# FFN hidden activations: transpose moved from TensorE to VectorE 32×32 blocks plus a DRAM round trip, with w_down rows repacked on the host

A Trainium2 kernel in Tile, reviewed for correctness before it was run.

## The reference

~~~python
import jax, jax.numpy as jnp
from jax import lax
import numpy as np
D_MODEL = 1024
BATCH = 1
SEQ = 256
DEPTH = 1
HEAD_DIM = 64
N_HEADS_DSA = (D_MODEL // 2) // HEAD_DIM
N_HEADS_MOBA = (D_MODEL // 2) // HEAD_DIM
W_DSA = N_HEADS_DSA * HEAD_DIM
W_MOBA = N_HEADS_MOBA * HEAD_DIM
N_IDX_HEADS = 4
IDX_DIM = 64
DSA_TOPK = 256
MOBA_BLOCK = 256
MOBA_TOPK = 3
D_FF = ((8 * D_MODEL // 3 + 255) // 256) * 256
D_PLE = 256
ROPE_THETA = 10000.0
EPS = 1e-6
DSA_Q_BLOCK = 128
MOBA_Q_BLOCK = 16
IN_SPLITS = (W_DSA, HEAD_DIM, HEAD_DIM, N_IDX_HEADS * IDX_DIM, IDX_DIM, N_IDX_HEADS,
             W_MOBA, W_MOBA, W_MOBA)
N_IN = sum(IN_SPLITS)
kernel_name = "hymba_dsa_moba_hybrid_layer"
def rmsnorm(x, g):
    xf = x.astype(jnp.float32)
    y = xf * lax.rsqrt(jnp.mean(xf * xf, axis=-1, keepdims=True) + EPS)
    return (y * g.astype(jnp.float32)).astype(x.dtype)
def layernorm(x, g):
    xf = x.astype(jnp.float32)
    mu = jnp.mean(xf, axis=-1, keepdims=True)
    var = jnp.mean(jnp.square(xf - mu), axis=-1, keepdims=True)
    return ((xf - mu) * lax.rsqrt(var + EPS) * g.astype(jnp.float32)).astype(x.dtype)
def rope(x, pos):
    half = x.shape[-1] // 2
    inv = ROPE_THETA ** (-jnp.arange(half, dtype=jnp.float32) / half)
    ang = pos.astype(jnp.float32)[:, None] * inv[None, :]
    cos = jnp.cos(ang)[:, None, :]
    sin = jnp.sin(ang)[:, None, :]
    x1 = x[..., :half].astype(jnp.float32)
    x2 = x[..., half:].astype(jnp.float32)
    return jnp.concatenate([x1 * cos - x2 * sin, x2 * cos + x1 * sin], axis=-1).astype(x.dtype)
def dsa_attention(q, k, v, q_idx, k_idx, w_idx):
    B, L, H, D = q.shape
    top = min(DSA_TOPK, L // 4)
    n_blocks = L // DSA_Q_BLOCK
    key_pos = jnp.arange(L)
    b_ix = jnp.arange(B)[:, None, None]
    w_s = w_idx.astype(jnp.float32) * (N_IDX_HEADS ** -0.5) * (IDX_DIM ** -0.5)
    scale = D ** -0.5
    def one_block(c):
        t0 = c * DSA_Q_BLOCK
        qb = lax.dynamic_slice_in_dim(q, t0, DSA_Q_BLOCK, axis=1)
        qib = lax.dynamic_slice_in_dim(q_idx, t0, DSA_Q_BLOCK, axis=1)
        wb = lax.dynamic_slice_in_dim(w_s, t0, DSA_Q_BLOCK, axis=1)
        qpos = t0 + jnp.arange(DSA_Q_BLOCK)
        causal = key_pos[None, :] <= qpos[:, None]
        rel = jax.nn.relu(jnp.einsum('bthd,bsd->bths', qib, k_idx).astype(jnp.float32))
        score = jnp.einsum('bth,bths->bts', wb, rel)
        score = jnp.where(causal[None], score, -jnp.inf)
        _, idx = lax.top_k(score, top)
        ks = k[b_ix, idx]
        vs = v[b_ix, idx]
        valid = idx <= qpos[None, :, None]
        logits = jnp.einsum('bthd,btkd->bthk', qb, ks).astype(jnp.float32) * scale
        logits = jnp.where(valid[:, :, None, :], logits, -jnp.inf)
        prob = jax.nn.softmax(logits, axis=-1).astype(v.dtype)
        return jnp.einsum('bthk,btkd->bthd', prob, vs)
    out = lax.map(one_block, jnp.arange(n_blocks))
    return out.transpose(1, 0, 2, 3, 4).reshape(B, L, H, D)
def moba_attention(q, k, v):
    B, L, H, D = q.shape
    nb = -(-L // MOBA_BLOCK)
    pad = nb * MOBA_BLOCK - L
    kp = jnp.pad(k, ((0, 0), (0, pad), (0, 0), (0, 0)))
    vp = jnp.pad(v, ((0, 0), (0, pad), (0, 0), (0, 0)))
    k_blk = kp.reshape(B, nb, MOBA_BLOCK, H, D).transpose(0, 3, 1, 2, 4)
    v_blk = vp.reshape(B, nb, MOBA_BLOCK, H, D).transpose(0, 3, 1, 2, 4)
    k_mean = jnp.mean(k_blk.astype(jnp.float32), axis=3)
    n_sel = min(MOBA_TOPK, nb - 1)
    b_ix = jnp.arange(B)[:, None, None, None]
    h_ix = jnp.arange(H)[None, None, :, None]
    blk_ids = jnp.arange(nb)
    own_off = jnp.arange(MOBA_BLOCK)
    scale = D ** -0.5
    n_chunks = L // MOBA_Q_BLOCK
    def one_chunk(c):
        t0 = c * MOBA_Q_BLOCK
        j = t0 // MOBA_BLOCK
        qb = lax.dynamic_slice_in_dim(q, t0, MOBA_Q_BLOCK, axis=1)
        qpos = t0 + jnp.arange(MOBA_Q_BLOCK)
        k_own = lax.dynamic_slice_in_dim(kp, j * MOBA_BLOCK, MOBA_BLOCK, axis=1)
        v_own = lax.dynamic_slice_in_dim(vp, j * MOBA_BLOCK, MOBA_BLOCK, axis=1)
        own_mask = (j * MOBA_BLOCK + own_off)[None, :] <= qpos[:, None]
        l_own = jnp.einsum('bthd,bshd->bths', qb, k_own).astype(jnp.float32) * scale
        l_own = jnp.where(own_mask[None, :, None, :], l_own, -jnp.inf)
        if n_sel == 0:
            prob = jax.nn.softmax(l_own, axis=-1).astype(v.dtype)
            return jnp.einsum('bths,bshd->bthd', prob, v_own)
        gate = jnp.einsum('bthd,bhnd->bthn', qb.astype(jnp.float32), k_mean)
        gate = jnp.where(blk_ids < j, gate, -jnp.inf)
        _, sel = lax.top_k(gate, n_sel)
        valid = sel < j
        k_sel = k_blk[b_ix, h_ix, sel]
        v_sel = v_blk[b_ix, h_ix, sel]
        l_past = jnp.einsum('bthd,bthnsd->bthns', qb, k_sel).astype(jnp.float32) * scale
        l_past = jnp.where(valid[..., None], l_past, -jnp.inf)
        l_past = l_past.reshape(B, MOBA_Q_BLOCK, H, n_sel * MOBA_BLOCK)
        prob = jax.nn.softmax(jnp.concatenate([l_past, l_own], axis=-1), axis=-1).astype(v.dtype)
        p_past = prob[..., :n_sel * MOBA_BLOCK]
        p_own = prob[..., n_sel * MOBA_BLOCK:]
        v_sel = v_sel.reshape(B, MOBA_Q_BLOCK, H, n_sel * MOBA_BLOCK, D)
        return (jnp.einsum('bthk,bthkd->bthd', p_past, v_sel)
                + jnp.einsum('bths,bshd->bthd', p_own, v_own))
    out = lax.map(one_chunk, jnp.arange(n_chunks))
    return out.transpose(1, 0, 2, 3, 4).reshape(B, L, H, D)
def setup_inputs(seed: int = 0) -> dict:
    key = jax.random.key(seed)
    ks = jax.random.split(key, 16)
    f32 = jnp.float32
    nrm = lambda k, shape, fan_in: jax.random.normal(k, shape, f32) * (fan_in ** -0.5)
    gain = lambda k, n: 1.0 + 0.02 * jax.random.normal(k, (DEPTH, n), f32)
    return {
        "x": jax.random.normal(ks[0], (BATCH, SEQ, D_MODEL), f32),
        "p": jax.random.normal(ks[1], (DEPTH, BATCH, SEQ, D_PLE), f32),
        "g_attn": gain(ks[2], D_MODEL),
        "w_in": nrm(ks[3], (DEPTH, D_MODEL, N_IN), D_MODEL),
        "g_idx_k": gain(ks[4], IDX_DIM),
        "w_out": nrm(ks[5], (DEPTH, W_DSA + W_MOBA, D_MODEL), W_DSA + W_MOBA),
        "g_ffn": gain(ks[6], D_MODEL),
        "w_gate": nrm(ks[7], (DEPTH, D_MODEL, D_FF), D_MODEL),
        "w_up": nrm(ks[8], (DEPTH, D_MODEL, D_FF), D_MODEL),
        "w_down": nrm(ks[9], (DEPTH, D_FF, D_MODEL), D_FF),
        "g_ple": gain(ks[10], D_MODEL),
        "w_ple_gate": nrm(ks[11], (DEPTH, D_MODEL, D_MODEL), D_MODEL),
        "w_ple_proj": nrm(ks[12], (DEPTH, D_PLE, D_MODEL), D_PLE),
        "g_final": 1.0 + 0.02 * jax.random.normal(ks[13], (D_MODEL,), f32),
    }
def reference(x, p, g_attn, w_in, g_idx_k, w_out, g_ffn, w_gate, w_up, w_down,
              g_ple, w_ple_gate, w_ple_proj, g_final):
    B, L, _ = x.shape
    pos = jnp.arange(L)
    offs = [int(o) for o in np.cumsum(IN_SPLITS)[:-1]]
    h = x
    for i in range(DEPTH):
        a = rmsnorm(h, g_attn[i])
        proj = a @ w_in[i]
        qa, ka, va, qi, ki, wi, qb, kb, vb = jnp.split(proj, offs, axis=-1)
        qa = rope(qa.reshape(B, L, N_HEADS_DSA, HEAD_DIM), pos)
        ka = rope(ka.reshape(B, L, 1, HEAD_DIM), pos)[:, :, 0]
        qi = rope(qi.reshape(B, L, N_IDX_HEADS, IDX_DIM), pos)
        ki = rope(layernorm(ki, g_idx_k[i]).reshape(B, L, 1, IDX_DIM), pos)[:, :, 0]
        qb = rope(qb.reshape(B, L, N_HEADS_MOBA, HEAD_DIM), pos)
        kb = rope(kb.reshape(B, L, N_HEADS_MOBA, HEAD_DIM), pos)
        vb = vb.reshape(B, L, N_HEADS_MOBA, HEAD_DIM)
        y_a = dsa_attention(qa, ka, va, qi, ki, wi).reshape(B, L, W_DSA)
        y_b = moba_attention(qb, kb, vb).reshape(B, L, W_MOBA)
        h = h + jnp.concatenate([y_a, y_b], axis=-1) @ w_out[i]
        f = rmsnorm(h, g_ffn[i])
        h = h + (jax.nn.silu(f @ w_gate[i]) * (f @ w_up[i])) @ w_down[i]
        u = rmsnorm(h, g_ple[i])
        h = h + jax.nn.sigmoid(u @ w_ple_gate[i]) * (p[i] @ w_ple_proj[i])
    return rmsnorm(h, g_final)
_drawn_inputs = setup_inputs
def setup_inputs(seed=0):
    import zlib
    import numpy as np
    out = dict(_drawn_inputs(seed))
    spreads = {}
    factors = {'g_attn': 2.886, 'g_idx_k': 4.099, 'g_ffn': 4.084, 'g_ple': 8.0, 'g_final': 2.734}
    for name, (base, spread) in spreads.items():
        noise = np.random.default_rng([zlib.crc32(name.encode()), seed]).standard_normal(out[name].shape)
        drawn = base * np.exp(spread * noise) if base else spread * noise
        out[name] = __import__('jax').numpy.asarray(drawn.astype(out[name].dtype))
    for name, factor in factors.items():
        out[name] = (out[name] * factor).astype(out[name].dtype)
    return out
~~~

## The kernel before

This version passed the check below.

~~~python
from contextlib import ExitStack
import concourse.bass as bass
import concourse.tile as tile
from concourse import mybir
from concourse.masks import make_identity
from concourse._compat import with_exitstack
F32 = mybir.dt.float32
F32R = mybir.dt.float32r
BF16 = mybir.dt.bfloat16
I32 = mybir.dt.int32
AF = mybir.ActivationFunctionType
ALU = mybir.AluOpType
AX = mybir.AxisListType
P = 128
D = 1024
KD = D // P
NT = 2
DFF = 2816
KF = DFF // P
NQ = 512
EPS = 1e-6
BIG = 1e30
NEG = -3.0e38
SENT = -3.3e38
TOPK = 64
LOOK = 3
WARM = 33
NS = 2
W0 = 452
AW = 1 + 256 + W0
URG = 100
IN_GROUPS = [(512, 964), (964, 1476), (1476, 1988), (1988, 2500), (0, 512)]
FF_BLOCKS = [(b * NQ, min(NQ, DFF - b * NQ)) for b in range((DFF + NQ - 1) // NQ)]
def _chunks():
    out = []
    order = [(1, k, 1) for k in range(NS)] + [(1, k, 2) for k in range(NS, KD, 2)]
    order += [(g, k, 4) for g in range(2, 5) for k in (0, 4)]
    out += [(f"g{g}", k, nk, IN_GROUPS[g][1] - IN_GROUPS[g][0], "w_in", IN_GROUPS[g][0]) for g, k, nk in order]
    out.append(("pp", 0, 2, D, "w_ple_proj", 0))
    out += [("wo", k0, 2, D, "w_out", 0) for k0 in (4, 6, 0, 2)]
    for b, (f0, fw) in enumerate(FF_BLOCKS):
        if 2 * fw > NQ:
            out += [(f"f{b}_{j}", k0, 4, fw, w, f0) for j, w in enumerate(("w_gate", "w_up")) for k0 in (0, 4)]
        else:
            out += [(f"f{b}_0", k0, 4, 2 * fw, ("w_gate", "w_up"), f0) for k0 in (0, 4)]
    out += [("wd", k0, 2, D, "w_down", 0) for k0 in range(0, KF, 2)]
    out += [(f"pg{c}", k0, 4, NQ, "w_ple_gate", c * NQ) for c in range(2) for k0 in (0, 4)]
    return out
CHUNKS = _chunks()
@with_exitstack
def layer_kernel(
    ctx: ExitStack,
    tc: tile.TileContext,
    xa: bass.AP,
    x: bass.AP,
    pT: bass.AP,
    w: bass.AP,
    g_k: bass.AP,
    g_ffn: bass.AP,
    g_ple: bass.AP,
    g_fin: bass.AP,
    cs: bass.AP,
    out: bass.AP,
):
    nc = tc.nc
    ctx.enter_context(tc.manual_schedule(engines={mybir.EngineType.PE}))
    cst = ctx.enter_context(tc.tile_pool(name="cst", bufs=1))
    wp = ctx.enter_context(tc.tile_pool(name="wp", bufs=3))
    act = ctx.enter_context(tc.tile_pool(name="act", bufs=1))
    sm = ctx.enter_context(tc.tile_pool(name="sm", bufs=2))
    ps_acc = ctx.enter_context(tc.tile_pool(name="ps_acc", bufs=4, space=bass.MemoryType.PSUM))
    ps_aux = ctx.enter_context(tc.tile_pool(name="ps_aux", bufs=4, space=bass.MemoryType.PSUM))
    def acc(name):
        return ps_acc.tile([P, NQ], F32, tag="acc", name=name)
    def aux(name):
        return ps_aux.tile([P, NQ], F32, tag="aux", name=name)
    chunks, off = [], 0
    for kind, k0, nk, width, _, _ in CHUNKS:
        n = P * nk * width
        chunks.append((kind, k0, w[off : off + n].rearrange("(p n) -> p n", p=P), nk, width))
        off += n
    index = {(c[0], c[1]): i for i, c in enumerate(chunks)}
    ready = {}
    state = {"hi": 0, "lo": 0}
    tiles = {}
    def load(upto):
        while state["hi"] <= min(upto, len(chunks) - 1):
            i = state["hi"]
            kind, k0, src, nk, cw = chunks[i]
            n = nk * cw
            if nk == 1:
                raw = a2.tile([P, n], F32, tag="pr", name=f"raw{i}", bufs=4)
            elif kind == "g1":
                if k0 < 6:
                    if k0 == 2:
                        state["g1"] = act.tile([P, 2048], F32, tag="yH", name="raw_g1")
                    raw = state["g1"][:, (k0 - 2) // 2 * n : (k0 // 2) * n]
                else:
                    raw = act.tile([P, n], F32, tag="yL", name=f"raw{i}")
            else:
                raw = wp.tile([P, 2048], F32, tag="raw", name=f"raw{i}")
            nc.sync.dma_start(raw[:, :n], src)
            if i == len(chunks) - 1:
                hi = state["ff"].tile([P, 2048], F32R, tag="hidH", name=f"hi{i}", bufs=1)
            elif nk == 1:
                hi = a2.tile([P, n], F32R, tag="rt2", name=f"hi{i}")
            elif kind == "g1":
                hi = at.tile([P, n], F32R, tag={2: "qbT", 4: "kbT", 6: "vb"}[k0], name=f"hi{i}")
            else:
                hi = wp.tile([P, 2048], F32R, tag="hi", name=f"hi{i}")
            step = cw * max(1, min(nk, 1024 // cw))
            for o in range(0, n, step):
                nc.scalar.copy(hi[:, o : o + step], raw[:, o : o + step])
            tiles[i] = (raw, hi)
            state["hi"] += 1
    def split(upto):
        load(upto)
        while state["lo"] <= min(upto, len(chunks) - 1):
            i = state["lo"]
            kind, k0, src, nk, cw = chunks[i]
            n = nk * cw
            raw, hi = tiles.pop(i)
            if i == len(chunks) - 1:
                lo = state["ff"].tile([P, 2048], F32R, tag="hidL", name=f"lo{i}", bufs=1)
            elif nk == 1:
                lo = a2.tile([P, n], F32R, tag="r0", name=f"lo{i}")
            elif kind == "g1":
                if k0 < 6:
                    if k0 == 2:
                        state["g1l"] = act.tile([P, 2048], F32R, tag="pp", name="lo_g1")
                    lo = state["g1l"][:, (k0 - 2) // 2 * n : (k0 // 2) * n]
                else:
                    lo = at.tile([P, n], F32R, tag="idxT", name=f"lo{i}")
            else:
                lo = wp.tile([P, 2048], F32R, tag="lo", name=f"lo{i}")
            step = cw * max(1, min(nk, 1024 // cw))
            for o in range(0, n, step):
                e = o + step
                nc.vector.tensor_tensor(
                    lo[:, o:e], raw[:, o:e], hi[:, o:e].bitcast(F32), op=ALU.subtract
                )
            ready[i] = (
                hi[:, :n].rearrange("p (k w) -> p k w", k=nk),
                lo[:, :n].rearrange("p (k w) -> p k w", k=nk),
            )
            state["lo"] += 1
    def need(kind, k0):
        i = index[(kind, k0)]
        load(i + LOOK)
        ahead = (1 if k0 == 0 else 2) if kind in ("g2", "g3", "g4") else 0
        split(i + ahead)
        return ready[i]
    def mm3(ps, aH, aL, wH, wL, start, stop):
        nc.tensor.matmul(ps, aH, wH, start=start, stop=False)
        nc.tensor.matmul(ps, aH, wL, start=False, stop=False)
        nc.tensor.matmul(ps, aL, wH, start=False, stop=stop)
    def urgent():
        return tc.high_priority(offset=URG)
    def tsl(t):
        return slice(t * P, (t + 1) * P)
    def rsqrt(m, n, name):
        y = sm.tile([P, n], F32, tag=f"rs_y{n}", name=f"{name}_y", bufs=6)
        i = sm.tile([P, n], I32, tag=f"rs_i{n}", name=f"{name}_i")
        a = sm.tile([P, n], F32, tag=f"rs_a{n}", name=f"{name}_a")
        h = sm.tile([P, n], F32, tag=f"rs_h{n}", name=f"{name}_h")
        nc.vector.tensor_scalar(i, m.bitcast(I32), 1, None, op0=ALU.arith_shift_right)
        nc.vector.tensor_scalar(y.bitcast(I32), i, -1.0, float(0x5F3759DF), op0=ALU.mult, op1=ALU.add)
        nc.vector.tensor_scalar(h, m, -0.5, None, op0=ALU.mult)
        for _ in range(3):
            if n == 1:
                nc.vector.scalar_tensor_tensor(a, y, h, y, op0=ALU.mult, op1=ALU.mult)
            else:
                nc.vector.tensor_tensor(a, y, y, op=ALU.mult)
                nc.vector.tensor_tensor(a, a, h, op=ALU.mult)
            nc.vector.scalar_tensor_tensor(y, a, 1.5, y, op0=ALU.add, op1=ALU.mult)
        return y
    actx = ExitStack()
    at = actx.enter_context(tc.tile_pool(name="at", bufs=1))
    a2 = actx.enter_context(tc.tile_pool(name="a2", bufs=2))
    wz = wp.tile([P, P], BF16, tag="pTr", name="wz", bufs=1)
    nc.vector.memset(wz, 0.0)
    wps = aux("warm")
    for i in range(WARM):
        nc.tensor.matmul(wps[:, :P], wz, wz, start=i == 0, stop=i == WARM - 1)
    XH = act.tile([P, KD, 256], F32R, tag="XH", name="XH")
    XL = act.tile([P, KD, 256], F32R, tag="XL", name="XL")
    g0 = {}
    pair = {}
    def load_a(k):
        if k < NS:
            raw = a2.tile([P, AW], F32, tag="pT", name=f"a{k}", bufs=2)
            hi = a2.tile([P, W0], F32R, tag="lg", name=f"ahi{k}")
            lo = a2.tile([P, W0], F32R, tag="rel", name=f"alo{k}")
        else:
            if k % 2 == 0:
                pair["raw"] = wp.tile([P, 2048], F32, tag="raw", name=f"a{k}")
                pair["hi"] = wp.tile([P, 2048], F32R, tag="hi", name=f"ahi{k}")
                pair["lo"] = wp.tile([P, 2048], F32R, tag="lo", name=f"alo{k}")
            j = k % 2
            raw = pair["raw"][:, j * AW : (j + 1) * AW]
            hi = pair["hi"][:, j * W0 : (j + 1) * W0]
            lo = pair["lo"][:, j * W0 : (j + 1) * W0]
        nc.sync.dma_start(raw, xa[k * P * AW : (k + 1) * P * AW].rearrange("(p n) -> p n", p=P))
        gain, xk, wk = raw[:, 0:1], raw[:, 1:257], raw[:, 257:AW]
        nc.scalar.activation(XH[:, k, :], xk, AF.Copy, scale=gain)
        if k == 0:
            nc.vector.tensor_copy(hi, wk)
        else:
            nc.scalar.copy(hi, wk)
        nc.vector.scalar_tensor_tensor(
            XL[:, k, :], xk, gain, XH[:, k, :].bitcast(F32), op0=ALU.mult, op1=ALU.subtract
        )
        nc.vector.tensor_tensor(lo, wk, hi.bitcast(F32), op=ALU.subtract)
        g0[k] = (hi, lo)
    for k in range(KD):
        load_a(k)
        if k < NS:
            split(k)
    split(NS + 2)
    load(NS + 3)
    h = act.tile([P, NT, D], F32, tag="h", name="h")
    nc.sync.dma_start(h, x)
    cst_cs = cst.tile([P, NT, P], F32, tag="cs", name="cst_cs")
    nc.sync.dma_start(cst_cs, cs)
    gk = cst.tile([P, 64], F32, tag="gk", name="gk")
    nc.sync.dma_start(gk, g_k.partition_broadcast(P))
    mm = sm.tile([P, 2 * NT], F32, tag="mm", name="mm")
    m_x = mm[:, 0:NT]
    ssx = sm.tile([P, NT], F32, tag="ssx", name="ssx")
    for t in range(NT):
        junk = wp.tile([P, D], BF16, tag="pTr", name=f"junk{t}", bufs=1)
        nc.scalar.activation(junk, h[:, t, :], AF.Square, accum_out=ssx[:, t : t + 1])
    load(NS + 5)
    ident = cst.tile([P, P], F32, tag="ident", name="ident")
    make_identity(nc, ident)
    ones = cst.tile([P, 1], F32, tag="ones", name="ones")
    nc.gpsimd.memset(ones, 1.0)
    with actx:
        cadd = at.tile([P, 256], F32, tag="cadd", name="cadd")
        init = at.tile([P, 256], F32, tag="init", name="init")
        for tl, fill in ((cadd, BIG), (init, NEG)):
            nc.gpsimd.memset(tl, 0.0)
            nc.gpsimd.affine_select(
                out=tl[:, P:256], in_=tl[:, P:256], pattern=[[-1, P]], compare_op=ALU.is_ge,
                fill=fill, base=0, channel_multiplier=1,
            )
        kcs = at.tile([P, NT, P], F32, tag="kcs", name="kcs")
        qcs = at.tile([P, NT, P], F32, tag="qcs", name="qcs")
        yH = act.tile([P, KD, 256], F32R, tag="yH", name="yH")
        yL = act.tile([P, KD, 256], F32R, tag="yL", name="yL")
        idxT = at.tile([P, 4, 256], F32, tag="idxT", name="idxT")
        qbT = at.tile([P, 4, 256], F32, tag="qbT", name="qbT")
        kbT = at.tile([P, 4, 256], F32, tag="kbT", name="kbT")
        r0b = at.tile([P, NT, 8, 64], F32, tag="qaT", name="r0b")
        va = at.tile([P, NT, 64], F32, tag="va", name="va")
        vb = at.tile([P, NT, NQ], F32, tag="vb", name="vb")
        w4 = at.tile([P, NT, 4], F32, tag="w4", name="w4")
        dmask = at.tile([P, NT, 256], F32, tag="dmask", name="dmask")
        plan = {}
        def tick(*key):
            for f in plan.pop(key, ()):
                f()
        def piece(g, pss, k, ts):
            if g == 0:
                (wH, wL), r = g0[k], slice(None)
            else:
                c0 = max(c[1] for c in chunks if c[0] == f"g{g}" and c[1] <= k)
                wH, wL = need(f"g{g}", c0)
                wH, wL = wH[:, k - c0, :], wL[:, k - c0, :]
            width = wH.shape[1]
            for n, (aT, wT) in enumerate(((XH, wH), (XL, wH), (XH, wL)) if len(ts) > 1 and k else ((XH, wH), (XH, wL), (XL, wH))):
                for t in ts:
                    nc.tensor.matmul(
                        pss[t][:, :width], aT[:, k, tsl(t)], wT,
                        start=k == 0 and n == 0, stop=k == KD - 1 and n == 2,
                    )
        def group(g, pss, first=0):
            for i in range(first, KD):
                for k in (i - i % 2, i - i % 2 + 1):
                    piece(g, pss, k, (i % 2,))
                tick(f"g{g}", i)
        def rope(dst, src, tab, nh, name):
            t2 = a2.tile([P, 8, 64], F32, tag="rt2", name=f"{name}_t2")
            nc.vector.tensor_tensor(dst, src, tab[:, 0:64].unsqueeze(1).to_broadcast([P, nh, 64]), op=ALU.mult)
            nc.vector.tensor_tensor(
                t2[:, :nh, 0:32], src[:, :, 32:64], tab[:, 64:96].unsqueeze(1).to_broadcast([P, nh, 32]), op=ALU.mult
            )
            nc.vector.tensor_tensor(
                t2[:, :nh, 32:64], src[:, :, 0:32], tab[:, 96:128].unsqueeze(1).to_broadcast([P, nh, 32]), op=ALU.mult
            )
            nc.vector.tensor_tensor(dst, dst, t2[:, :nh, :], op=ALU.add)
        r0s = {}
        rxk = {}
        def norm_g0(pss):
            mv = sm.tile([P, NT, 2], F32, tag="mv", name="mv", bufs=1)
            for t in range(NT):
                st = sm.tile([P, 6], F32, tag="st", name=f"st{t}")
                nc.vector.bn_stats(st, pss[t][:, 384:448])
                nc.vector.bn_aggr(mv[:, t, :], st)
            nc.vector.tensor_scalar(m_x, ssx, 1.0 / D, EPS, op0=ALU.mult, op1=ALU.add)
            nc.vector.scalar_tensor_tensor(mm[:, NT : 2 * NT], m_x, EPS, mv[:, :, 1], op0=ALU.mult, op1=ALU.add)
            rr = rsqrt(mm, 2 * NT, "rx")
            rx, sk = rr[:, 0:NT], rr[:, NT : 2 * NT]
            rq = sm.tile([P, NT], F32, tag="rq", name="rq", bufs=1)
            nc.vector.tensor_scalar(rq, rx, -0.125, None, op0=ALU.mult)
            rxk["rx"] = rx
            for t in range(NT):
                nc.vector.tensor_scalar(kcs[:, t, :], cst_cs[:, t, :], rx[:, t : t + 1], None, op0=ALU.mult)
            for t in range(NT):
                nc.gpsimd.tensor_scalar(qcs[:, t, :], cst_cs[:, t, :], rq[:, t : t + 1], None, op0=ALU.mult)
            state["sk"] = mv, sk
        def evac_g0(pss):
            rx, (mv, sk) = rxk["rx"], state["sk"]
            for t in range(NT):
                nc.scalar.activation(va[:, t, :], pss[t][:, 64:128], AF.Copy, scale=rx[:, t : t + 1])
                nc.vector.tensor_scalar(
                    w4[:, t, :], pss[t][:, 448:452], rx[:, t : t + 1], 0.0625, op0=ALU.mult, op1=ALU.mult
                )
            for t in range(NT):
                r0 = r0b[:, t, :, :]
                kn = sm.tile([P, 64], F32, tag="kn", name=f"kn{t}")
                nc.vector.tensor_scalar(
                    kn, pss[t][:, 384:448], mv[:, t, 0:1], sk[:, t : t + 1], op0=ALU.subtract, op1=ALU.mult
                )
                nc.vector.tensor_tensor(kn, kn, gk, op=ALU.mult)
                rope(r0[:, 6:8, :], kn.unsqueeze(1).to_broadcast([P, 2, 64]), cst_cs[:, t, :], 2, f"ki{t}")
                rope(r0[:, 0:6, :], pss[t][:, 0:384].rearrange("p (h d) -> p h d", d=64), kcs[:, t, :], 6, f"r0{t}")
                nc.vector.tensor_copy(r0[:, 1, :], r0[:, 0, :])
                r0s[t] = r0
        def transpose4(src, dstT, t, name):
            pt = aux(name)
            for b in range(4):
                nc.tensor.transpose(pt[:, b * P : (b + 1) * P], src[:, b * P : (b + 1) * P], ident)
            with urgent():
                nc.scalar.copy(dstT[:, :, tsl(t)], pt.rearrange("p (b n) -> p b n", b=4))
        def tp_idx(t):
            transpose4(r0s[t].rearrange("p h d -> p (h d)"), idxT, t, f"tidx{t}")
        ropes = {}
        def evac_rope(g, pss, tabs, name):
            for t in range(NT):
                r = a2.tile([P, 8, 64], F32, tag="r0", name=f"{name}{t}")
                rope(r, pss[t].rearrange("p (h d) -> p h d", d=64), tabs[:, t, :], 8, f"{name}{t}")
                ropes[(g, t)] = r
        def tp_rope(g, t, dstT):
            transpose4(ropes[(g, t)].rearrange("p h d -> p (h d)"), dstT, t, f"tr{g}{t}")
        scores = {}
        def qk_idx(t):
            n = (t + 1) * P
            s = scores[t] = a2.tile([P, 256], F32, tag="score", name=f"score{t}")
            off = 256 - n
            rels = []
            for e in range(2):
                ps = aux(f"qki{t}_{e}")
                r = slice(64 * e, 64 * e + 64)
                for i in range(2):
                    nc.tensor.matmul(
                        ps[:, i * n : (i + 1) * n], idxT[r, 1 + i, tsl(t)], idxT[r, 3, 0:n], start=True, stop=True
                    )
                rel = a2.tile([P, NQ], F32, tag="rel", name=f"rel{t}_{e}")
                nc.scalar.activation(rel[:, : 2 * n], ps[:, : 2 * n], AF.Relu)
                rels.append(rel)
            for hd in range(4):
                i = hd // 2
                prev = init[:, off:256] if hd == 0 else s[:, :n]
                nc.vector.scalar_tensor_tensor(
                    s[:, :n], rels[hd % 2][:, i * n : (i + 1) * n], w4[:, t, hd : hd + 1], prev, op0=ALU.mult, op1=ALU.add
                )
        def topk(t):
            n = (t + 1) * P
            off = 256 - n
            s = scores[t]
            m8 = sm.tile([P, 8], F32, tag="m8", name=f"m8_{t}")
            for _ in range(TOPK // 8):
                nc.vector.max(m8, s[:, :n])
                nc.vector.match_replace(s[:, :n], m8, s[:, :n], SENT)
            nc.vector.tensor_scalar(dmask[:, t, :n], s[:, :n], -3.2e38, BIG, op0=ALU.is_gt, op1=ALU.mult)
            nc.vector.tensor_tensor(dmask[:, t, :n], dmask[:, t, :n], cadd[:, off:256], op=ALU.max)
        class Unit:
            def __init__(self, kind, t, h0):
                self.kind, self.t, self.h0 = kind, t, h0
                self.n = (t + 1) * P
                self.nb = NQ // self.n
                self.name = f"{kind}{t}{h0}"
            def qk(self):
                t, n, nb = self.t, self.n, self.nb
                nh = 2 * nb
                pss = [aux(f"qk_{self.name}{e}") for e in range(2)]
                for i in range(nb):
                    for e in range(2):
                        r = slice(64 * e, 64 * e + 64)
                        pair = self.h0 // 2 + i
                        if self.kind == "a":
                            q, k = qaT[r, pair, tsl(t)], idxT[r, 0, 0:n]
                        else:
                            q, k = qbT[r, pair, tsl(t)], kbT[r, pair, 0:n]
                        nc.tensor.matmul(pss[e][:, i * n : (i + 1) * n], q, k, start=True, stop=True)
                mask = dmask[:, t, :n] if self.kind == "a" else cadd[:, 256 - n : 256]
                self.pr = []
                mn = sm.tile([P, 8], F32, tag="mn", name=f"mn_{self.name}", bufs=3)
                su = sm.tile([P, 8], F32, tag="su", name=f"su_{self.name}", bufs=3)
                rc = sm.tile([P, 8], F32, tag="rc", name=f"rc_{self.name}", bufs=3)
                for e in range(2):
                    ps = pss[e]
                    lg = a2.tile([P, NQ], F32, tag="lg", name=f"lg_{self.name}{e}")
                    pr = a2.tile([P, NQ], F32, tag="pr", name=f"pr_{self.name}{e}", bufs=4)
                    for i in range(nb):
                        sl = slice(i * n, (i + 1) * n)
                        j = e * nb + i
                        nc.vector.tensor_tensor_reduce(
                            lg[:, sl], ps[:, sl], mask, 1.0, 3.0e38, ALU.add, ALU.min, mn[:, j : j + 1]
                        )
                    for i in range(nb):
                        sl = slice(i * n, (i + 1) * n)
                        j = e * nb + i
                        nc.scalar.activation(
                            pr[:, sl], lg[:, sl], AF.Exp, bias=mn[:, j : j + 1], scale=-1.0, accum_out=su[:, j : j + 1]
                        )
                    je = slice(e * nb, (e + 1) * nb)
                    nc.vector.reciprocal(rc[:, je], su[:, je])
                    p3 = pr.rearrange("p (i n) -> p i n", i=nb)
                    nc.vector.tensor_tensor(p3, p3, rc[:, je].unsqueeze(2).to_broadcast([P, nb, n]), op=ALU.mult)
                    self.pr.append(pr)
                self.pT = a2.tile([P, 2, NQ], F32, tag="pT", name=f"pT_{self.name}", bufs=2)
            def tp(self, e):
                pt = aux(f"pt_{self.name}{e}")
                for b in range(4):
                    nc.tensor.transpose(pt[:, b * P : (b + 1) * P], self.pr[e][:, b * P : (b + 1) * P], ident)
                with urgent():
                    nc.scalar.copy(self.pT[:, e, :], pt)
            def pv(self):
                t, nb = self.t, self.nb
                ns = t + 1
                pv = aux(f"pv_{self.name}")
                for i in range(nb):
                    for s in range(ns):
                        for e in range(2):
                            hd = self.h0 + 2 * i + e
                            v = va[:, s, :] if self.kind == "a" else vb[:, s, hd * 64 : (hd + 1) * 64]
                            b = i * ns + s
                            nc.tensor.matmul(
                                pv[64 * e : 64 * e + 64, i * P : (i + 1) * P],
                                v, self.pT[:, e, b * P : (b + 1) * P], start=s == 0, stop=s == ns - 1,
                            )
                k0 = (0 if self.kind == "a" else 4) + self.h0 // 2
                src = pv[:, : nb * P].rearrange("p (k n) -> p k n", k=nb)
                with urgent():
                    nc.scalar.copy(yH[:, k0 : k0 + nb, tsl(t)], src)
                    nc.vector.tensor_tensor(
                        yL[:, k0 : k0 + nb, tsl(t)], src, yH[:, k0 : k0 + nb, tsl(t)].bitcast(F32), op=ALU.subtract
                    )
        B = [Unit("b", t, h0) for t, h0 in ((0, 0), (1, 0), (1, 4))]
        A = [Unit("a", t, h0) for t, h0 in ((0, 0), (1, 0), (1, 4))]
        def at_tick(key, *fs):
            plan.setdefault(key, []).extend(fs)
        def tp(u, e):
            return lambda: u.tp(e)
        at_tick(("g3", 2), lambda: tp_rope(1, 0, qbT))
        at_tick(("g3", 3), lambda: tp_rope(1, 1, qbT))
        at_tick(("g3", 4), lambda: tp_idx(0))
        at_tick(("g3", 5), lambda: tp_idx(1))
        at_tick(("g3", 7), lambda: qk_idx(0))
        at_tick(("g4", 0), lambda: qk_idx(1), lambda: tp_rope(2, 0, kbT))
        at_tick(("g4", 1), lambda: tp_rope(2, 1, kbT))
        at_tick(("g4", 2), B[0].qk)
        at_tick(("g4", 3), B[1].qk)
        at_tick(("g4", 5), tp(B[0], 0))
        at_tick(("g4", 6), tp(B[0], 1))
        at_tick(("g4", 6), B[2].qk)
        at_tick(("g4", 7), B[0].pv, lambda: topk(0))
        at_tick(("pp", 0), tp(B[1], 0))
        at_tick(("pp", 0), lambda: topk(1))
        at_tick(("pp", 1), tp(B[1], 1))
        at_tick(("pp", 2), tp(B[2], 0))
        at_tick(("pp", 3), B[1].pv, tp(B[2], 1), lambda: tp_rope(4, 0, qaT))
        at_tick(("wb", 0), A[0].qk, lambda: tp_rope(4, 1, qaT))
        at_tick(("wb", 1), B[2].pv)
        at_tick(("wb", 2), A[1].qk)
        at_tick(("wb", 3), tp(A[0], 0))
        at_tick(("wb", 4), tp(A[0], 1))
        at_tick(("wb", 5), A[0].pv, A[2].qk)
        at_tick(("wb", 6), tp(A[1], 0))
        at_tick(("wb", 7), tp(A[1], 1))
        at_tick(("wa", 0), A[1].pv, tp(A[2], 0))
        at_tick(("wa", 1), tp(A[2], 1))
        at_tick(("wa", 2), A[2].pv)
        p0 = [aux(f"g0_{t}") for t in range(NT)]
        p1 = [acc(f"g1_{t}") for t in range(NT)]
        for k in range(KD):
            piece(0, p0, k, range(NT))
            if k < NS:
                piece(1, p1, k, range(NT))
        split(NS + 3)
        norm_g0(p0)
        split(NS + 4)
        group(1, p1, NS)
        rx = rxk["rx"]
        evac_rope(1, p1, qcs, "qb")
        split(NS + 5)
        evac_g0(p0)
        p2 = [acc(f"g2_{t}") for t in range(NT)]
        group(2, p2)
        evac_rope(2, p2, kcs, "kb")
        p3 = [acc(f"g3_{t}") for t in range(NT)]
        group(3, p3)
        for t in range(NT):
            nc.scalar.activation(vb[:, t, :], p3[t], AF.Copy, scale=rx[:, t : t + 1])
        p4 = [acc(f"g4_{t}") for t in range(NT)]
        qaT = at.tile([P, 4, 256], F32, tag="qaT", name="qaT")
        group(4, p4)
        evac_rope(4, p4, qcs, "qa")
        pp = act.tile([P, NT, D], F32, tag="pp", name="pp")
        pTr = wp.tile([P, 512], F32, tag="pTr", name="pTr", bufs=1)
        pTH = wp.tile([P, 2, 256], F32R, tag="pTH", name="pTH", bufs=1)
        pTL = wp.tile([P, 2, 256], F32R, tag="pTL", name="pTL", bufs=1)
        nc.sync.dma_start(pTr, pT)
        nc.scalar.copy(pTH.rearrange("p k n -> p (k n)"), pTr)
        nc.vector.tensor_tensor(
            pTL.rearrange("p k n -> p (k n)"), pTr, pTH.rearrange("p k n -> p (k n)").bitcast(F32), op=ALU.subtract
        )
        for t in range(NT):
            for c in range(2):
                ps = acc(f"pp{t}{c}")
                wH, wL = need("pp", 0)
                cc = slice(c * NQ, (c + 1) * NQ)
                for k in range(2):
                    mm3(ps, pTH[:, k, tsl(t)], pTL[:, k, tsl(t)], wH[:, k, cc], wL[:, k, cc], k == 0, k == 1)
                nc.scalar.copy(pp[:, t, cc], ps)
                tick("pp", 2 * t + c)
        po = {(t, c): acc(f"wo{t}{c}") for t in range(NT) for c in range(2)}
        def wo_mms(kk, t, c):
            wH, wL = need("wo", kk - kk % 2)
            cc = slice(c * NQ, (c + 1) * NQ)
            mm3(po[(t, c)], yH[:, kk, tsl(t)], yL[:, kk, tsl(t)], wH[:, kk % 2, cc], wL[:, kk % 2, cc], kk == 4, kk == 3)
        for t in range(NT):
            for kk in (4, 5, 6, 7):
                for c in range(2):
                    wo_mms(kk, t, c)
                tick("wb", 4 * t + kk - 4)
        i = 0
        for c in range(2):
            for kk in range(4):
                wo_mms(kk, 0, c)
                if kk % 2:
                    tick("wa", i)
                    i += 1
    gB = {}
    for nm, g in (("ffn", g_ffn), ("ple", g_ple), ("fin", g_fin)):
        gB[nm] = act.tile([P, D], F32, tag="gB", name=f"gB{nm}", bufs=2)
        nc.sync.dma_start(gB[nm], g.partition_broadcast(P))
    ff = state["ff"] = ctx.enter_context(tc.tile_pool(name="ff", bufs=2))
    hgs = {}
    def pre(t, c, g, ps):
        cc = slice(c * NQ, (c + 1) * NQ)
        with urgent():
            nc.vector.tensor_tensor(h[:, t, cc], h[:, t, cc], ps, op=ALU.add)
        hg = act.tile([P, NQ], F32, tag="hg", name=f"hg_{g}{t}{c}", bufs=3)
        with urgent():
            nc.vector.tensor_tensor(hg, h[:, t, cc], gB[g][:, cc], op=ALU.mult)
        hgs[(t, c)] = hg
    def trn(t, c, XHn, XLn, name):
        hg = hgs[(t, c)]
        pt = aux(f"ht_{name}{t}{c}")
        for b in range(4):
            nc.tensor.transpose(pt[:, b * P : (b + 1) * P], hg[:, b * P : (b + 1) * P], ident)
        pv = pt.rearrange("p (b n) -> p b n", b=4)
        kk = slice(4 * c, 4 * c + 4)
        with urgent():
            nc.scalar.copy(XHn[:, kk, tsl(t)], pv)
            nc.vector.tensor_tensor(XLn[:, kk, tsl(t)], pv, XHn[:, kk, tsl(t)].bitcast(F32), op=ALU.subtract)
    FH = act.tile([P, KD, 256], F32R, tag="XH", name="FH")
    FL = act.tile([P, KD, 256], F32R, tag="XL", name="FL")
    for c in range(2):
        pre(0, c, "ffn", po[(0, c)])
    for kk in range(4):
        wo_mms(kk, 1, 0)
    trn(0, 0, FH, FL, "f")
    pre(1, 0, "ffn", po[(1, 0)])
    for kk in range(4):
        wo_mms(kk, 1, 1)
        if kk == 1:
            trn(0, 1, FH, FL, "f")
    pre(1, 1, "ffn", po[(1, 1)])
    def rstd_h(t, name):
        s1 = sm.tile([P, 1], F32, tag="ss1", name=f"ss_{name}{t}")
        m1 = sm.tile([P, 1], F32, tag="m1", name=f"m_{name}{t}")
        sqt = ff.tile([P, D], BF16, tag="sqt", name=f"sq_{name}{t}", bufs=1)
        nc.scalar.activation(sqt, h[:, t, :], AF.Square, accum_out=s1)
        nc.vector.tensor_scalar(m1, s1, 1.0 / D, EPS, op0=ALU.mult, op1=ALU.add)
        return rsqrt(m1, 1, f"{name}{t}")
    hidH = ff.tile([P, KF, 256], F32R, tag="hidH", name="hidH", bufs=1)
    hidL = ff.tile([P, KF, 256], F32R, tag="hidL", name="hidL", bufs=1)
    rf = {0: rstd_h(0, "f")}
    def hid_T(b, t, hid, w):
        nb = w // P
        pt = aux(f"hidt{b}{t}")
        for i in range(nb):
            nc.tensor.transpose(pt[:, i * P : (i + 1) * P], hid[:, i * P : (i + 1) * P], ident)
        pv = pt[:, :w].rearrange("p (b n) -> p b n", b=nb)
        kk = slice(4 * b, 4 * b + nb)
        nc.scalar.copy(hidH[:, kk, tsl(t)], pv)
        nc.vector.tensor_tensor(hidL[:, kk, tsl(t)], pv, hidH[:, kk, tsl(t)].bitcast(F32), op=ALU.subtract)
    pend = []
    for b, (f0, w) in enumerate(FF_BLOCKS):
        pgu = {}
        both = 2 * w <= NQ
        cw = 2 * w if both else w
        for j in range(1 if both else 2):
            for t in range(NT):
                ps = acc(f"ff{b}{t}{j}")
                for k in range(KD):
                    wH, wL = need(f"f{b}_{j}", k - k % 4)
                    mm3(
                        ps[:, :cw], FH[:, k, tsl(t)], FL[:, k, tsl(t)], wH[:, k % 4, :], wL[:, k % 4, :],
                        k == 0, k == KD - 1,
                    )
                    if (b, j, t) == (0, 0, 0) and k in (4, 7):
                        trn(1, int(k == 7), FH, FL, "f")
                pgu[(j, t)] = ps
                if b == 0 and (j, t) == (0, 0):
                    rf[1] = rstd_h(1, "f")
                if pend:
                    hid_T(*pend.pop(0))
                if j == 0:
                    sg = ff.tile([P, NQ], F32, tag="sg", name=f"sg{b}{t}", bufs=3)
                    nc.scalar.activation(sg[:, :w], ps[:, :w], AF.Silu, scale=rf[t])
                    pgu[("s", t)] = sg
                if j == 1 or both:
                    up = ps[:, cw - w : cw]
                    hid = ff.tile([P, NQ], F32, tag="hid", name=f"hid{b}{t}", bufs=3)
                    nc.vector.scalar_tensor_tensor(
                        hid[:, :w], up, rf[t], pgu[("s", t)][:, :w], op0=ALU.mult, op1=ALU.mult
                    )
                    pend.append((b, t, hid, w))
    pd = {(t, c): acc(f"wd{t}{c}") for t in range(NT) for c in range(2)}
    TAILK = KF - 4
    def wd_mms(k, t, c):
        wH, wL = need("wd", k - k % 2)
        cc = slice(c * NQ, (c + 1) * NQ)
        mm3(pd[(t, c)], hidH[:, k, tsl(t)], hidL[:, k, tsl(t)], wH[:, k % 2, cc], wL[:, k % 2, cc], k == 0, k == KF - 1)
    for t, c in ((0, 0), (0, 1), (1, 0), (1, 1)):
        for k in range(2):
            wd_mms(k, t, c)
    for k in range(2, TAILK):
        for t in range(NT):
            for c in range(2):
                wd_mms(k, t, c)
        if k == 6:
            hid_T(*pend.pop(0))
    UH = act.tile([P, KD, 256], F32R, tag="XH", name="UH")
    UL = act.tile([P, KD, 256], F32R, tag="XL", name="UL")
    for t in range(NT):
        for c in range(2):
            for k in range(TAILK, KF):
                wd_mms(k, t, c)
                if (t, c, k) == (1, 1, TAILK + 1):
                    trn(0, 1, UH, UL, "u")
            pre(t, c, "ple", pd[(t, c)])
            if (t, c) == (1, 0):
                trn(0, 0, UH, UL, "u")
    ru = {0: rstd_h(0, "u")}
    def ple_mms(t, c, ps, o, w, hook=None):
        for k in range(KD):
            wH, wL = need(f"pg{c}", k - k % 4)
            mm3(
                ps[:, :w], UH[:, k, tsl(t)], UL[:, k, tsl(t)], wH[:, k % 4, o : o + w], wL[:, k % 4, o : o + w],
                k == 0, k == KD - 1,
            )
            if hook:
                hook(k)
    def ple_evac(t, f0, w, ps, prev, mid=None):
        cc = slice(f0, f0 + w)
        sg = ff.tile([P, NQ], F32, tag="sg", name=f"sgp{t}{f0}", bufs=3)
        nc.scalar.activation(sg[:, :w], ps[:, :w], AF.Sigmoid, scale=ru[t])
        nc.vector.tensor_tensor(sg[:, :w], sg[:, :w], pp[:, t, cc], op=ALU.mult)
        nc.vector.tensor_tensor(h[:, t, cc], h[:, t, cc], sg[:, :w], op=ALU.add)
        sqt = ff.tile([P, NQ], F32, tag="hid", name=f"sq_o{t}{f0}", bufs=3)
        s3 = sm.tile([P, 1], F32, tag="s3", name=f"s3{t}{f0}")
        if prev is None and t == 0:
            nc.scalar.activation(sqt[:, :w], h[:, t, cc], AF.Square, accum_out=s3)
        else:
            nc.vector.tensor_tensor_reduce(
                sqt[:, :w], h[:, t, cc], h[:, t, cc], 1.0, 0.0 if prev is None else prev, ALU.mult, ALU.add, s3
            )
        if mid:
            mid()
        if t == 0:
            nc.gpsimd.tensor_tensor(h[:, t, cc], h[:, t, cc], gB["fin"][:, cc], op=ALU.mult)
        else:
            nc.vector.tensor_tensor(h[:, t, cc], h[:, t, cc], gB["fin"][:, cc], op=ALU.mult)
        return s3
    def hook(k):
        if k in (4, 7):
            trn(1, int(k == 7), UH, UL, "u")
    eps = cst.tile([P, 1], F32, tag="eps", name="eps")
    nc.gpsimd.memset(eps, EPS)
    ps = acc("pg00")
    ple_mms(0, 0, ps, 0, NQ, hook)
    ru[1] = rstd_h(1, "u")
    sp = ple_evac(0, 0, NQ, ps, None)
    ps = acc("pg01")
    ple_mms(0, 1, ps, 0, NQ)
    sp = ple_evac(0, NQ, NQ, ps, sp)
    s0 = sp
    ps = acc("pg10")
    ple_mms(1, 0, ps, 0, NQ)
    with tc.manual_schedule(engines={mybir.EngineType.PE, mybir.EngineType.Activation, mybir.EngineType.DVE}):
        m = sm.tile([P, 1], F32, tag="m3", name="m30")
        nc.vector.tensor_scalar(m, s0, 1.0 / D, EPS, op0=ALU.mult, op1=ALU.add)
        r = rsqrt(m, 1, "o0")
        def out0():
            for a in (0, NQ):
                nc.scalar.activation(h[:, 0, a : a + NQ], h[:, 0, a : a + NQ], AF.Copy, scale=r)
                nc.sync.dma_start(out[tsl(0), a : a + NQ], h[:, 0, a : a + NQ])
        sp = ple_evac(1, 0, NQ, ps, None, out0)
        rt = sm.tile([P, 1], F32, tag="m3", name="rt")
        sums = [sp]
        for j in range(2):
            ps = acc(f"pg11{j}")
            ple_mms(1, 1, ps, j * 256, 256)
            sums.append(ple_evac(1, NQ + j * 256, 256, ps, sums[-1]))
        nc.scalar.activation(rt, sums[-1], AF.Sqrt, bias=eps, scale=1.0 / D)
        r = sm.tile([P, 1], F32, tag="m3r", name="r1")
        nc.vector.reciprocal(r, rt)
        cut = 384
        nc.vector.tensor_scalar(h[:, 1, cut:], h[:, 1, cut:], r, None, op0=ALU.mult)
        nc.sync.dma_start(out[tsl(1), cut:], h[:, 1, cut:])
        nc.scalar.activation(h[:, 1, :cut], h[:, 1, :cut], AF.Copy, scale=r)
        nc.scalar.dma_start(out[tsl(1), :cut], h[:, 1, :cut])
_INS = ["xa", "x", "pT", "w", "g_k", "g_ffn", "g_ple", "g_fin", "cs"]
_OUTS = [((256, D), "float32")]
def _tables():
    import numpy as np
    inv = (np.float64(10000.0) ** (-np.arange(32) / 32)).astype(np.float32)
    ang = (np.arange(256, dtype=np.float32)[:, None] * inv[None, :]).astype(np.float64)
    c, s = np.cos(ang).astype(np.float32), np.sin(ang).astype(np.float32)
    tab = np.concatenate([c, c, -s, s], axis=1)
    return np.ascontiguousarray(tab.reshape(2, P, P).transpose(1, 0, 2))
def _pack(inputs):
    import numpy as np
    a = {k: np.asarray(v) for k, v in inputs.items()}
    def rows(w):
        return np.ascontiguousarray(w.reshape(-1, P, w.shape[-1]).transpose(1, 0, 2))
    xT = a["x"][0].T.reshape(KD, P, 256)
    gT = a["g_attn"][0].reshape(KD, P, 1)
    w0 = a["w_in"][0][:, IN_GROUPS[0][0] : IN_GROUPS[0][1]].reshape(KD, P, W0)
    def cols(names, r0, r1, c0, width):
        names = names if isinstance(names, tuple) else (names,)
        n = width // len(names)
        return np.concatenate([a[name][0][r0:r1, c0 : c0 + n] for name in names], axis=1)
    flat = [rows(cols(name, k0 * P, (k0 + nk) * P, c0, width)).ravel() for _, k0, nk, width, name, c0 in CHUNKS]
    return {
        "xa": np.ascontiguousarray(np.concatenate([gT, xT, w0], axis=2)).ravel(),
        "x": rows(a["x"][0]),
        "pT": rows(np.ascontiguousarray(a["p"][0, 0].T)).reshape(P, -1),
        "w": np.concatenate(flat),
        "g_k": a["g_idx_k"][0],
        "g_ffn": a["g_ffn"][0],
        "g_ple": a["g_ple"][0],
        "g_fin": a["g_final"],
        "cs": _tables(),
    }
def kernel(**inputs):
    import numpy as _np
    import concourse.bacc as _bacc
    import concourse.tile as _tile
    from concourse import mybir as _mybir
    from concourse.bass_utils import run_bass_kernel_spmd as _run
    packed = _pack(inputs)
    nc = _bacc.Bacc("TRN2", target_bir_lowering=False, num_devices=1)
    arrays, args = {}, []
    for name in _INS:
        a = _np.ascontiguousarray(packed[name])
        arrays[f"in_{name}_dram"] = a
        args.append(nc.dram_tensor(f"in_{name}_dram", a.shape, _mybir.dt.from_np(a.dtype), kind="ExternalInput").ap())
    for i, (shape, dtype) in enumerate(_OUTS):
        dt = _mybir.dt.from_np(_np.dtype(dtype))
        args.append(nc.dram_tensor(f"out_{i}_dram", shape, dt, kind="ExternalOutput").ap())
    with _tile.TileContext(nc) as tc:
        layer_kernel(tc, *args)
    r = _run(nc, [arrays], core_ids=[0])
    return r.results[0]["out_0_dram"].reshape(1, 256, D)
~~~

## The change

The change takes the 44 PE transposes of the gated FFN product off TensorE. Each `hid` tile is transposed in 32×32 blocks on VectorE, written to a DRAM scratch tile and read back so that the feature blocks land on the right partitions. It is then split into `hidH`/`hidL` in a three-stage software pipeline (`hid_out`, `hid_in`, `hid_split`). The feature order this produces is matched by permuting the rows of `w_down` in `_pack`, and SBUF room comes from folding `sqt` into `sg` and trimming `hid` to two buffers.

~~~diff
--- before.py
+++ after.py
@@ -546,8 +546,9 @@
     gB = {}
     for nm, g in (("ffn", g_ffn), ("ple", g_ple), ("fin", g_fin)):
         gB[nm] = act.tile([P, D], F32, tag="gB", name=f"gB{nm}", bufs=2)
         nc.sync.dma_start(gB[nm], g.partition_broadcast(P))
+    dram = ctx.enter_context(tc.tile_pool(name="dram", bufs=3, space=bass.MemoryType.DRAM))
     ff = state["ff"] = ctx.enter_context(tc.tile_pool(name="ff", bufs=2))
     hgs = {}
     def pre(t, c, g, ps):
         cc = slice(c * NQ, (c + 1) * NQ)
@@ -582,25 +583,47 @@
     pre(1, 1, "ffn", po[(1, 1)])
     def rstd_h(t, name):
         s1 = sm.tile([P, 1], F32, tag="ss1", name=f"ss_{name}{t}")
         m1 = sm.tile([P, 1], F32, tag="m1", name=f"m_{name}{t}")
-        sqt = ff.tile([P, D], BF16, tag="sqt", name=f"sq_{name}{t}", bufs=1)
+        sqt = ff.tile([P, D], BF16, tag="sg", name=f"sq_{name}{t}", bufs=3)
         nc.scalar.activation(sqt, h[:, t, :], AF.Square, accum_out=s1)
         nc.vector.tensor_scalar(m1, s1, 1.0 / D, EPS, op0=ALU.mult, op1=ALU.add)
         return rsqrt(m1, 1, f"{name}{t}")
     hidH = ff.tile([P, KF, 256], F32R, tag="hidH", name="hidH", bufs=1)
     hidL = ff.tile([P, KF, 256], F32R, tag="hidL", name="hidL", bufs=1)
     rf = {0: rstd_h(0, "f")}
-    def hid_T(b, t, hid, w):
+    def hid_out(b, t, hid, w):
+        tb = ff.tile([P, NQ], F32, tag="hidB", name=f"hidb{b}{t}", bufs=2)
+        nc.vector.transpose(tb[:, :w], hid[:, :w])
+        dr = dram.tile([P, NQ], F32, tag="hidD", name=f"hidd{b}{t}")
+        nc.sync.dma_start(dr[:, :w], tb[:, :w])
+        return b, t, w, dr
+    def hid_in(b, t, w, dr):
+        ht = ff.tile([P, NQ], F32, tag="hidt", name=f"hidt{b}{t}", bufs=2)
+        n = w // 4
+        for g in range(4):
+            nc.sync.dma_start(
+                ht[32 * g : 32 * g + 32, :w].rearrange("p (s n) -> p s n", s=4),
+                dr[:, g * n : g * n + n].rearrange("(s j) n -> j s n", s=4),
+            )
+        return b, t, w, ht
+    def hid_split(b, t, w, ht):
         nb = w // P
-        pt = aux(f"hidt{b}{t}")
-        for i in range(nb):
-            nc.tensor.transpose(pt[:, i * P : (i + 1) * P], hid[:, i * P : (i + 1) * P], ident)
-        pv = pt[:, :w].rearrange("p (b n) -> p b n", b=nb)
+        pv = ht[:, :w].rearrange("p (s b i) -> p b s i", s=4, b=nb)
         kk = slice(4 * b, 4 * b + nb)
-        nc.scalar.copy(hidH[:, kk, tsl(t)], pv)
-        nc.vector.tensor_tensor(hidL[:, kk, tsl(t)], pv, hidH[:, kk, tsl(t)].bitcast(F32), op=ALU.subtract)
-    pend = []
+        hH = hidH[:, kk, tsl(t)].rearrange("p b (s i) -> p b s i", s=4)
+        nc.scalar.copy(hH, pv)
+        nc.vector.tensor_tensor(
+            hidL[:, kk, tsl(t)].rearrange("p b (s i) -> p b s i", s=4), pv, hH.bitcast(F32), op=ALU.subtract
+        )
+    hq = {"out": [], "in": []}
+    def hid_step(*new):
+        if hq["in"]:
+            hid_split(*hq["in"].pop(0))
+        if hq["out"]:
+            hq["in"].append(hid_in(*hq["out"].pop(0)))
+        if new:
+            hq["out"].append(hid_out(*new))
     for b, (f0, w) in enumerate(FF_BLOCKS):
         pgu = {}
         both = 2 * w <= NQ
         cw = 2 * w if both else w
@@ -617,21 +640,19 @@
                         trn(1, int(k == 7), FH, FL, "f")
                 pgu[(j, t)] = ps
                 if b == 0 and (j, t) == (0, 0):
                     rf[1] = rstd_h(1, "f")
-                if pend:
-                    hid_T(*pend.pop(0))
                 if j == 0:
                     sg = ff.tile([P, NQ], F32, tag="sg", name=f"sg{b}{t}", bufs=3)
                     nc.scalar.activation(sg[:, :w], ps[:, :w], AF.Silu, scale=rf[t])
                     pgu[("s", t)] = sg
                 if j == 1 or both:
                     up = ps[:, cw - w : cw]
-                    hid = ff.tile([P, NQ], F32, tag="hid", name=f"hid{b}{t}", bufs=3)
+                    hid = ff.tile([P, NQ], F32, tag="hid", name=f"hid{b}{t}", bufs=2)
                     nc.vector.scalar_tensor_tensor(
                         hid[:, :w], up, rf[t], pgu[("s", t)][:, :w], op0=ALU.mult, op1=ALU.mult
                     )
-                    pend.append((b, t, hid, w))
+                    hid_step(b, t, hid, w)
     pd = {(t, c): acc(f"wd{t}{c}") for t in range(NT) for c in range(2)}
     TAILK = KF - 4
     def wd_mms(k, t, c):
         wH, wL = need("wd", k - k % 2)
@@ -643,10 +664,10 @@
     for k in range(2, TAILK):
         for t in range(NT):
             for c in range(2):
                 wd_mms(k, t, c)
-        if k == 6:
-            hid_T(*pend.pop(0))
+        if k in (2, 6):
+            hid_step()
     UH = act.tile([P, KD, 256], F32R, tag="XH", name="UH")
     UL = act.tile([P, KD, 256], F32R, tag="XL", name="UL")
     for t in range(NT):
         for c in range(2):
@@ -672,9 +693,9 @@
         sg = ff.tile([P, NQ], F32, tag="sg", name=f"sgp{t}{f0}", bufs=3)
         nc.scalar.activation(sg[:, :w], ps[:, :w], AF.Sigmoid, scale=ru[t])
         nc.vector.tensor_tensor(sg[:, :w], sg[:, :w], pp[:, t, cc], op=ALU.mult)
         nc.vector.tensor_tensor(h[:, t, cc], h[:, t, cc], sg[:, :w], op=ALU.add)
-        sqt = ff.tile([P, NQ], F32, tag="hid", name=f"sq_o{t}{f0}", bufs=3)
+        sqt = ff.tile([P, NQ], F32, tag="hid", name=f"sq_o{t}{f0}", bufs=2)
         s3 = sm.tile([P, 1], F32, tag="s3", name=f"s3{t}{f0}")
         if prev is None and t == 0:
             nc.scalar.activation(sqt[:, :w], h[:, t, cc], AF.Square, accum_out=s3)
         else:
@@ -746,8 +767,12 @@
     def cols(names, r0, r1, c0, width):
         names = names if isinstance(names, tuple) else (names,)
         n = width // len(names)
         return np.concatenate([a[name][0][r0:r1, c0 : c0 + n] for name in names], axis=1)
+    def down(m):
+        parts = [m[f0 : f0 + n].reshape(4, n // P, 32, -1).transpose(1, 0, 2, 3).reshape(n, -1) for f0, n in FF_BLOCKS]
+        return np.concatenate(parts, axis=0)[None]
+    a["w_down"] = down(a["w_down"][0])
     flat = [rows(cols(name, k0 * P, (k0 + nk) * P, c0, width)).ravel() for _, k0, nk, width, name, c0 in CHUNKS]
     return {
         "xa": np.ascontiguousarray(np.concatenate([gT, xT, w0], axis=2)).ravel(),
         "x": rows(a["x"][0]),
~~~

## The check

The check is the build for the chip, then a run in the instruction-level simulator with its race detector on. The run must end, and the outputs must be finite and agree with the reference within bounds. The ways it can end:

A. it passes
B. a data race: two accesses to the same memory (SBUF, PSUM or DRAM) that nothing orders, a PSUM bank conflict among them
C. a semaphore race: a wait that different increments can meet, or an increment or clear that is not ordered with a wait and can change what the wait sees
D. deadlock or hang: instructions wait on each other for ever, whether the build finds the cycle, the simulator stops, or the run times out
E. NaN or inf turns up in an output or on the way
F. wrong values: finite, but they differ from the reference by more than the check allows
G. a read of memory that was never written or still holds another tile's data, or an access out of bounds
H. the build refuses the kernel: no space, an operand or instruction that the hardware rules do not allow, or a check of the builder such as low-precision accumulation
I. the chip stops the program with an error

## The review, before the run

**Layout (largest risk of wrong values).** The Trainium skill's VectorE page says the engine's transpose gives independently transposed 32×32 blocks.
- After `nc.vector.transpose`, tb[32s+j, 32c+i] = hid[32s+i, 32c+j].
- `hid_in` reads `dr[:, g*n : g*n+n]` as `(s j) n -> j s n` with n = w/4. So ht[32g+j, s·n+32b+i] = hid[32s+i, g·n+32b+j].
- `hid_split` views this as `(s b i) -> p b s i`; i = w/(4·nb) = 32 for w = 512 and for w = 256. So hidH[32g+j, 4·blk+b, token 32s+i] holds feature f0 + g·n + 32b + j.
- `down` reshapes each block to (g, b, j) and transposes to (b, g, j). Row b·128+32g+j is then feature g·(n/4)+32b+j, the same map.
- The last block (w = 256, nb = 2, k = 20..21) fits too. Contraction order is the only numeric difference.

**Pipeline counts.** There are 12 hid tiles. Call i splits item i−2, reads back item i−1 and writes out item i. After the loop, `in` holds item 10 and `out` holds item 11. The call at k = 2 splits 10 and reads 11; the call at k = 6 splits 11.
- Items 10 and 11 fill k = 20, 21, first used in the tail (TAILK = 18).
- Item 9 (k = 16..19) is split at call 11, before any `wd_mms`.
- No `hidH` slice is read before it is written.

**Ordering of buffers.**
- `hid` (2): written and transposed by VectorE in the same step.
- `hidB` (2): VectorE writes, the store DMA reads.
- `hidD` (DRAM, 3): one store, four loads.
- `hidt` (2): four loads into disjoint 32-partition ranges, then the ScalarE copy and VectorE subtract.

All are pool tiles, so slot-release waits for `hid`, `hidB` and `hidt` are generated, and RAW waits for all four, including DMA to DMA through DRAM. That wait is needed, since sharing a queue does not order a read after a write. Several DMAs into one tile is already done with `raw_g1`.

**Slots and deadlock.**
- `sg` (3) now takes sqt_f0, sqt_f1, sg00, sg01 in code order. The two junk tiles free themselves after one ScalarE op, and sqt_f1 depends only on `po` matmuls earlier in PE order.
- At the tail, u0 and u1 depend on `pd` matmuls issued before the matmuls that feed `sgp`.
- In the hid tags, each release depends only on earlier items.
- SP now mixes hid DMAs with weight loads. That may cost time, but no hid DMA depends on a later weight load.
- `hidH`/`hidL` reuse by the last chunk still starts at `need("pg0", 0)`, after all `wd_mms`.

**SBUF space, bytes per partition.** cst ≈ 1856, wp 79872, act 63488, sm ≈ 2208: 147424 in all. The `ff` pool is 2·22528 + 2048·(3+2+2+2) = 63488, against `at`+`a2` ≈ 61984 in the same region. The peak is about 210912 of about 212,800, leaving about 2 KB. It is tight but fits. `sqt` is 1024 bf16 = 2048 bytes, the size of an `sg` slot.

**Operands.**
- The split uses three free dims (nb, 4, 32). The skill's VectorE operand page gives `tensor_tensor` three 3-D patterns, so this fits.
- SBUF DMA sides keep partitions in dim 0; the (s j) reordering is on the DRAM side only. Runs are 512 or 256 bytes.
- F32R outputs are still produced by a ScalarE copy and a VectorE subtract.
- Block 5 writes and reads only `[:, :256]` of tb, dr and ht, so no unwritten bytes are read.

**PSUM.** `hidt` leaves the `aux` tag, which only lowers pressure. PE order is otherwise unchanged.

**Least trusted place.** `nc.vector.transpose(tb[:, :w], hid[:, :w])` in fp32 over [128, 512]: it is the first use of this instruction here. The chain depends on its block-local meaning and on 4-byte support. The thin SBUF margin comes second.

Chances: A 86%, B 2%, C 1%, D 2%, E 1%, F 3%, G 1%, H 4%, I 0%.

Forecast: A.

## The result

The version passed the check. It also gave the right result on a Trainium2 chip.

## Why

**Row order of `w_down`.** The device no longer puts the FFN features in natural order, and the host moves the weight rows to match.
- Take feature 200 of block 0 (w = 512). The 32×32 block transpose of column 200 = 32·6 + 8 puts it at `tb[32s+8, 192+i]`.
- `dr[:, g * n : g * n + n]` with g = 1 covers columns 128 to 255. The value lands on partition 32·1 + 8 = 40, at offset s·128 + 64 + i.
- The view `"p (s b i) -> p b s i"` reads that as b = 2, so it is `hidH[40, 2, 32s+i]`.
- `down` sends feature 200 = (g 1, b 2, j 8) to row 2·128 + 32 + 8 = 296, which is k = 2, partition 40. The two agree.
- The narrow block agrees too. Its feature 100 goes to k = 21, partition 36, on both sides.

Leaving out `.transpose(1, 0, 2, 3)` in `down` would keep every shape legal and pair activations with the wrong weight rows, giving finite wrong values (not run).

**The regrouping across partitions.** A DMA takes the partition of an SBUF operand from dim 0 only. `hid_in` respects this. Each of its four loads writes `ht[32 * g : 32 * g + 32, :w]` with partitions first, and the `"(s j) n -> j s n"` reordering sits on the DRAM side. By the Trainium skill's "DMA: Bandwidth & Descriptors" page, stepping partitions in a later SBUF dim puts data in unrelated bytes (not run).

**DMA to DMA through DRAM.** The store `nc.sync.dma_start(dr[:, :w], tb[:, :w])` and the four loads run on the same queue, which does not order a read after a write. What orders them is that `dr` is a tile of the `dram` pool, so its accesses are tracked and each load waits for the store. The race detector was on and found nothing.

**Filling and draining the pipeline.** There are 12 items, from six blocks and two token tiles. Counting calls from 0, call i splits item i−2, so after the block loop items 10 and 11 are still open.
- `if k in (2, 6):` supplies the two missing calls. The first splits item 10 and reads back item 11, and the second splits item 11.
- These are the slices k = 20 and 21, first read in the tail, which starts at TAILK = 18.
- Keeping the earlier single call at k = 6 would have left item 11 unsplit, and the tail would have read unwritten parts of `hidH` and `hidL` (not run).

**Slots.** The `sg` tag now also holds the squares of `rstd_h`. Each of those tiles has one ScalarE writer and no reader, so its slot comes free once that write is done. Two slots are enough for `hid`: its one reader, the VectorE transpose, is issued in the `hid_step` call right after its write.

**SBUF room.** By the code's sizes, the pools need about 210,912 bytes per partition, against about 208 KiB. Had the change kept both the separate `sqt` and three `hid` buffers, the sum would be about 215,008 and would not fit by this count (not run). The build accepted the version. The allocator's exact figure is not shown.

**Numerics.** The new path moves fp32 values without arithmetic, and the hi/lo split is the same copy and subtract as before. The order of the contraction changes.

**Not settled.** No run with a part left out is shown, so the outcome of each slip is an inference. Whether the change is faster is not shown either.

## On a chip

A simulator pass is no proof that the loads from `hidD` see landed data under real DMA timing; what the race detector checked is the order, and by the Trainium skill's "DMA: Bandwidth & Descriptors" page a load that reads what an earlier store wrote needs the wait on the store's completion semaphore, on one queue too. Here a Trainium2 run also gave the right result, which supports both the wait and the fp32 block transpose on the chip, but no timing is shown.

## The review in hindsight

The review was right. The deciding step was following one index through all four stages to "feature g·(n/4)+32b+j, the same map", and checking the 256-wide block separately, where the group width and block count differ. The second was the count "The call at k = 2 splits 10 and reads 11; the call at k = 6 splits 11", which closes the drain, where a missing call would have left part of `hidH` unwritten.

Its least trusted place, `nc.vector.transpose(tb[:, :w], hid[:, :w])` on 4-byte data, was left open and not closed by a line. Nothing in the code before the change uses that instruction, so it was left to the build and the run. The 4% it gave the build refusal reflects that honestly. The SBUF sum was worked with real sizes and ended on the right side of the limit.

## What to carry to other kernels

When a transpose is replaced by a block transpose plus data movement, follow one concrete element through every view to its final partition and column, and do the same for the host-side permutation of the operand it meets. Repeat it for the odd-sized last block. When a pipeline gains a stage, count the items still open after the loop and match them against the drain calls before the first reader. For a bounce through DRAM, find what makes the load wait for the store, because a shared queue does not.
